# A change to a kernel

A Trainium2 kernel in raw Bass. Each change is traced through the code before it is run; then its result is given, and at the end why.

## The inputs

From the reference program:

~~~python
D_MODEL = 1024
BATCH = 1
SEQ = 256
DEPTH = 1
N_MEM = 256
SSD_EXPAND = 2
D_INNER = SSD_EXPAND * D_MODEL
SSD_HEAD_DIM = 64
SSD_HEADS = D_INNER // SSD_HEAD_DIM
SSD_GROUPS = 4
SSD_STATE = 128
CONV_WIDTH = 4
SSD_CHUNK = 128
XBC_DIM = D_INNER + 2 * SSD_GROUPS * SSD_STATE
MLA_HEADS = 16
QK_NOPE_DIM = 64
QK_ROPE_DIM = 32
QK_HEAD_DIM = QK_NOPE_DIM + QK_ROPE_DIM
V_HEAD_DIM = 64
Q_LORA_RANK = 384
KV_LORA_RANK = 256
ROPE_THETA = 10000.0
Q_BLOCK = 128
XA_HEADS = 4
XA_HEAD_DIM = D_MODEL // XA_HEADS
N_EXPERT_GROUPS = 4
EXPERTS_PER_GROUP = 8
N_EXPERTS = N_EXPERT_GROUPS * EXPERTS_PER_GROUP
TOP_K = 2
D_EXPERT = 256
RMS_EPS = 1e-6
IN_SPLITS = (D_INNER, XBC_DIM, SSD_HEADS, Q_LORA_RANK, KV_LORA_RANK, QK_ROPE_DIM, D_MODEL, D_MODEL)
IN_PROJ_DIM = D_INNER + XBC_DIM + SSD_HEADS + Q_LORA_RANK + KV_LORA_RANK + QK_ROPE_DIM + 2 * D_MODEL
PLE_DIM = 256
MIX_WIDTH = D_MODEL
HG_WIDTH = D_MODEL // 2
HG_HEADS = 4
HG_DK = HG_WIDTH // HG_HEADS
HG_CHUNK = 64
def setup_inputs(seed=0):
    out = dict(first_inputs(seed))
    for name, value in second_inputs(seed + 1).items():
        if name != "x":
            out[name + "_2"] = value
    return out
def setup_inputs(seed=0):
    import zlib
    import numpy as np
    out = dict(_drawn_inputs(seed))
    spreads = {}
    factors = {'ssd_norm': 3.183,
     'q_a_norm': 8.0,
     'kv_a_norm': 4.364,
     'norm_xattn': 5.792,
     'norm_mem': 3.575,
     'b_router_group': 22.523,
     'b_router_expert': 25.839,
     'hg_out_norm_2': 2.814,
     'norm_moe': 6.75,
     'sb_out_norm_2': 2.807}
    for name, (base, spread) in spreads.items():
        noise = np.random.default_rng([zlib.crc32(name.encode()), seed]).standard_normal(out[name].shape)
        drawn = base * np.exp(spread * noise) if base else spread * noise
        out[name] = jnp.asarray(drawn.astype(out[name].dtype))
    for name, factor in factors.items():
        out[name] = (out[name] * factor).astype(out[name].dtype)
    return out
~~~

## The kernel

This version passes the check below. Parts that the changes do not touch are left out, as marked.

~~~python
import numpy as np
import concourse.bass as bass
from concourse import mybir
F32 = mybir.dt.float32
F32R = mybir.dt.float32r
I32 = mybir.dt.int32
U8 = mybir.dt.uint8
ALU = mybir.AluOpType
ACT = mybir.ActivationFunctionType
AX = mybir.AxisListType
KB = 1024
NEG = -1.0e30
EPS = 1e-6
NRAW = 4
NSPL = 3
PIECE = 2048
CAP = 64
def flat(x):
    if x is None:
        return []
    if isinstance(x, list):
        return [t for y in x for t in flat(y)]
    return [x]
class Prog:
    ENGINES = ("pe", "act", "dve", "pool", "sp")
    def __init__(self, part):
        self.part = part
        self.q = {e: [] for e in self.ENGINES}
        self.held = {e: [] for e in self.ENGINES}
        self.count = {}
        self.table, self.tables = None, {}
    TABLES = {ACT.Ln: "natural_log_exp_and_others", ACT.Exp: "natural_log_exp_and_others",
              ACT.Silu: "silu_and_others", ACT.Sigmoid: "sigmoid_and_others", ACT.Sin: "silu_and_others"}
    def put(self, e, fn, after, chain=True):
        waits = flat(after) + self.held[e]
        self.held[e] = []
        if chain and e in ("act", "dve", "pool") and self.q[e]:
            waits.append((e, len(self.q[e]) - 1, self.part))
        self.q[e].append((fn, waits, None))
        return e, len(self.q[e]) - 1, self.part
    def dma(self, out, in_, sem, after=None, eng="sp"):
        waits = flat(after) + self.held[eng]
        self.held[eng] = []
        self.count[sem] = self.count.get(sem, 0) + 16
        self.q[eng].append((lambda e: e.dma_start(out, in_), waits, sem))
        return "dma", sem, self.count[sem]
    def last(self):
        return [(e, len(self.q[e]) - 1, self.part) for e in ("pe", "act", "dve", "pool") if self.q[e]]
    def barrier(self):
        for e in ("pe", "act", "dve", "pool"):
            self.held[e] += [t for t in self.last() if t[0] != e]
    def act(self, out, in_, func, after=None, chain=True, **kw):
        table = self.TABLES.get(func, self.table)
        if table != self.table:
            self.table = self.tables[len(self.q["act"])] = table
        return self.put("act", lambda e: e.activation(out, in_, func, **kw), after, chain)
    def tt(self, out, a, b, op, after=None, chain=True):
        return self.put("dve", lambda e: e.tensor_tensor(out, a, b, op), after, chain)
    def ts(self, out, a, s1, s2, op0, op1=None, after=None):
        if op1 is None:
            return self.put("dve", lambda e: e.tensor_scalar(out, a, s1, None, op0), after)
        return self.put("dve", lambda e: e.tensor_scalar(out, a, s1, s2, op0, op1), after)
    def stt(self, out, a, s, b, op0, op1, after=None):
        return self.put("dve", lambda e: e.scalar_tensor_tensor(out=out, in0=a, scalar=s, in1=b, op0=op0, op1=op1), after)
    def red(self, out, a, op, after=None):
        return self.put("dve", lambda e: e.tensor_reduce(out, a, AX.X, op), after)
    def copy(self, out, a, after=None):
        return self.put("dve", lambda e: e.tensor_copy(out, a), after)
    def mm(self, out, lhsT, rhs, start=True, stop=True, after=None, loose=False):
        return self.put("pe", lambda e: e.matmul(out, lhsT, rhs, start=start, stop=stop, skip_group_check=loose), after)
    def tr(self, out, in_, ident, after=None):
        return self.put("pe", lambda e: e.transpose(out, in_, ident), after)
    def emit(self, nc, sems):
        need = {e: set() for e in self.ENGINES}
        plans = {}
        for e in self.ENGINES:
            seen, plan = {}, []
            for fn, waits, sem in self.q[e]:
                best = {}
                for t in waits:
                    if t[0] != "dma" and t[2] != self.part:
                        continue
# ... lines 83 to 97 left out
        for e, n, _ in self.last():
            need[e].add(n)
        value = {}
        for e in self.ENGINES:
            n, value[e] = 0, {}
            for i in sorted(need[e]):
                n += 1
                value[e][i] = n
        def run(e, eng):
            for i, (fn, todo, sem) in enumerate(plans[e]):
                if e == "act" and i in self.tables:
                    eng.preload_act_table_set(self.tables[i])
                for key, n in todo:
                    if isinstance(key, str):
                        eng.wait_ge(sems[key + self.part], value[key][n])
                    else:
                        eng.wait_ge(sems[key[1]], n)
                ins = fn(eng)
                if sem is not None:
                    ins.then_inc(sems[sem], 16)
                elif i in need[e]:
                    ins.then_inc(sems[e + self.part], 1)
            for key, n, _ in self.last():
                eng.wait_ge(sems[key + self.part], value[key][n])
        return run
class Weights:
    def __init__(self, P, raw, hi, lo, seq):
        self.P, self.raw, self.hi, self.lo, self.seq = P, raw, hi, lo, seq
        self.base, self.slots = 0, len(hi)
        self.rec = []
        self.nload = self.nsplit = self.i = 0
        self.limit = len(seq) if seq is not None else 0
        self.split_tok, self.load_tok, self.free_tok = {}, {}, {}
    def _load(self, j):
        views, n = self.seq[j][:2]
        s = j % NRAW
        tok = None
        for off, a, b, v in views:
            dst = self.raw[s][:, off:off + a * b].rearrange("p (a b) -> p a b", a=a) if len(views) == 1 else None
            if dst is None:
                tot = sum(x[2] for x in views)
                dst = self.raw[s][:, 0:a * tot].rearrange("p (a b) -> p a b", a=a)[:, :, off:off + b]
            tok = self.P.dma(dst, v, f"w{s}", after=self.split_tok.get(j - NRAW))
        self.load_tok[j] = tok
    def _split(self, j):
        n, maps = self.seq[j][1:]
        s, d = j % NRAW, (j - self.base) % self.slots
        raw, hi, lo = self.raw[s], self.hi[d], self.lo[d]
        for dst, src in maps or [(lambda x: x[:, 0:n], lambda x: x[:, 0:n])]:
            t = self.P.act(dst(hi), src(raw), ACT.Copy, after=[self.load_tok[j], self.free_tok.get(j - self.slots)], chain=False)
            self.split_tok[j] = self.P.tt(dst(lo), src(raw), dst(hi).bitcast(F32), ALU.subtract,
                                          after=[t, self.load_tok[j], self.free_tok.get(j - self.slots)], chain=False)
    def ahead(self):
        while self.nsplit < self.limit and self.nsplit < self.i + self.slots and \
                (self.nsplit < self.slots or self.nsplit - self.slots in self.free_tok):
            while self.nload < len(self.seq) and self.nload <= self.nsplit:
                self._load(self.nload)
                self.nload += 1
            self._split(self.nsplit)
            self.nsplit += 1
        while self.nload < len(self.seq) and self.nload - NRAW < self.nsplit:
            self._load(self.nload)
            self.nload += 1
    def next(self, views, maps=None, out=None):
        kt, cols = views[0][1], sum(v[2] for v in views)
        n = kt * cols
        assert n <= PIECE
        self.rec.append((views, n, maps))
        if self.seq is None:
            i = self.i
            self.i += 1
            self.free_tok[i] = None
            d = 0
            tok = None
        else:
            i = self.i
            self.ahead()
            self.i += 1
            d = (i - self.base) % self.slots
            tok = self.split_tok[i]
        n = out or n
        assert n <= PIECE
        h = self.hi[d][:, 0:n].rearrange("p (a b) -> p a b", a=kt)
        l = self.lo[d][:, 0:n].rearrange("p (a b) -> p a b", a=kt)
        return h, l, tok, i
    def free(self, i, tok):
        self.free_tok[i] = tok
    def state(self):
        return self.nload, self.nsplit, self.i, dict(self.load_tok)
    def enter(self, P, state, limit, hi, lo):
        self.P, self.limit = P, limit
        self.nload, self.nsplit, self.i, load = state
        self.hi, self.lo, self.base, self.slots = hi, lo, self.i, len(hi)
        self.load_tok = dict(load)
        self.split_tok = {j: None for j in range(self.nsplit)}
        self.free_tok = {j: None for j in range(self.i)}
class Banks:
    def __init__(self, P, banks):
        self.P, self.banks, self.i = P, banks, 0
        self.tok = [None] * len(banks)
    def get(self, among=None):
        among = among or range(len(self.banks))
        among = list(among)
        b = among[self.i % len(among)]
        self.i += 1
        t, self.tok[b] = self.tok[b], None
        return b, self.banks[b], t
    def free(self, b, tok):
        self.tok[b] = flat(tok)
NCONST = 8
def constants():
    p = np.arange(128)
    ident = np.eye(128, dtype=np.float32)
# ... lines 211 to 224 left out
    cst = np.concatenate([ident, qk, sl, st, tri, perm, extra], axis=1)
    masks = np.zeros((128, 7, 128), np.float32)
    for i in range(7):
        L = 2 << i
        same = (p[:, None] // L) == (p[None, :] // L)
        masks[:, i, :] = same & ((p[:, None] % L) < L // 2) & ((p[None, :] % L) >= L // 2)
    reset = np.tile((np.arange(1024) % 64 != 0).astype(np.float32)[None, :], (128, 1))
    slots = np.concatenate([np.tile(np.arange(256, dtype=np.float32)[None, :], (128, 1)),
                            (128 * np.arange(16)[None, :] + p[:, None]).astype(np.float32)], axis=1)
    return {"c_slots": slots, "c_mat": cst, "c_masks": masks.reshape(128, 7 * 128), "c_reset": reset}
def program(nc, I, out, parts, mem, seq, bounds, taps=None):
    P = parts["start"]
    W = Weights(P, mem["raw"], mem["hi"][:NSPL], mem["lo"][:NSPL], seq)
    W.limit = bounds[0]
    B = Banks(P, mem["ps"])
    ends = []
    def enter(name, state, limit, count, more=0):
        nonlocal P
        P = parts[name]
        P.count = dict(count)
        W.enter(P, state, limit, mem["hi"][:NSPL + more], mem["lo"][:NSPL + more])
        B.P = P
        B.tok = [None] * len(B.banks)
        busy[0] = None
    def tap(name, ap, after):
        if taps is not None:
            t = P.dma(taps[name], ap, "taps", after=after)
            for e in ("pe", "act", "dve"):
                P.held[e].append(t)
    def kp(v, kt):
        return v.rearrange("(k p) n -> p k n", p=128)
    XUh, XUl, H, T8, T8b = mem["XUh"], mem["XUl"], mem["H"], mem["T8"], mem["T8b"]
    cst, ones = mem["cst"], mem["ones"]
    ident = cst[:, 0:128]
    n_qk, n_sl, n_st, tri, perm = (cst[:, 128 * i:128 * (i + 1)] for i in range(1, 6))
    invf, iota = cst[:, 768:769], cst[:, 776:808]
    masks = mem["masks"]
    vec = mem["vec"]
    small = mem["small"]
    R = mem["R"]
    xin = R("xin", [128, 2, 1024], F32, 0)
    vraw = R("vraw", [128, 2, 128], F32, 16 * KB)
    t_x = P.dma(xin[:, :, :], I["x"][0].rearrange("(t p) d -> p t d", p=128), "x")
    P.dma(cst[:, :], I["c_mat"], "const")
    vecs = [("conv_w", I["conv_w"].rearrange("o k (t p) -> (o k t) p", p=128), 96),
            ("conv_b", I["conv_b"].rearrange("o (t p) -> (o t) p", p=128), 24),
            ("norm_mix", I["norm_mix"].rearrange("o (t p) -> (o t) p", p=128), 8),
# ... lines 272 to 277 left out
            ("norm_final", I["norm_final"].rearrange("(t p) -> t p", p=128), 8)]
    vecs += [(n, I[n].rearrange("o (t p) -> (o t) p", p=128), k) for n, k in (
        ("attn_pre_norm_2", 8), ("hg_out_norm_2", 4), ("sb_out_norm_2", 4), ("attn_post_norm_2", 8),
        ("ffn_pre_norm_2", 8), ("ffn_post_norm_2", 8), ("hg_lower_gamma_2", 8))]
    col, at = {}, 0
    for name, view, n in vecs:
        assert at // 128 == (at + n - 1) // 128
        P.dma(vraw[at % 128:at % 128 + n, at // 128, :], view, "const")
        col[name] = vec[:, at:at + n]
        at += n
    nvec = at
    dtb, alog = small[:, 0:1], small[:, 1:2]
    dsk = small[:, 8:24]
    for c in range(4):
        P.dma(small[32 * c:32 * c + 32, 0:1], I["dt_bias"].rearrange("o h -> h o"), "const")
        P.dma(small[32 * c:32 * c + 32, 1:2], I["a_log"].rearrange("o h -> h o"), "const")
    d32 = small[:, 32:64]
    P.dma(d32, I["d_skip"].broadcast_to([128, 32]), "const")
    brt = mem["brt"]
    P.dma(brt[:, 0:4], I["b_router_group"].broadcast_to([128, 4]), "const")
    P.dma(brt[:, 4:36], I["b_router_expert"].broadcast_to([128, 32]), "const")
    posi = mem["posi"]
    P.dma(posi[:, :], I["positions"].broadcast_to([128, 256]), "const")
    mraw = R("mraw", [128, 896], F32, 24 * KB)
    P.dma(mraw[:, :], I["c_masks"], "const")
    t_c = ("dma", "const", "all")
    P.put("pool", lambda e: e.tensor_copy(masks[:, :], mraw[:, :]), [t_c])
    t_ones = P.put("pool", lambda e: e.memset(ones[:, :], 1.0), None)
    epsc = small[:, 2:3]
    t_eps = P.put("pool", lambda e: e.memset(epsc, EPS), None)
    if seq is not None:
        W.ahead()
    for j in range(2):
        t_dsk = P.copy(dsk[64 * j:64 * j + 64, :],
                       d32[64 * j:64 * j + 64, :].rearrange("p (i two) -> p two i", two=2)[:, j, :], after=[t_c])
    def split(h, l, src, after):
        t = P.act(h, src, ACT.Copy, after=after)
        return P.tt(l, src, h.bitcast(F32), ALU.subtract, after=[t] + flat(after))
    busy = [None]
    def norm(src, nt, D, gain, dst, after, ng=1):
        n, half = ng * nt, nt // 2 if nt % 4 == 0 else 0
        t = P.act(T8[:, 0:n, :], src[:, 0:n, :], ACT.Square, after=[after, busy[0]])
        for k in range(n):
            t_hg = P.act(T8b[:, k, :], src[:, k, :], ACT.Copy, scale=gain[:, k:k + 1])
        v = T8[:, 0:n, :].rearrange("p (g k) n -> p g k n", g=ng)
        if half:
            t = P.tt(v[:, :, 0:half, :], v[:, :, 0:half, :], v[:, :, half:nt, :], ALU.add, after=[t])
        b, ps, tf = B.get()
        m = half or nt
        for k in range(m):
            tm = P.mm(ps[:, 0:256 * ng], ones[:, :], v[:, :, k, :], k == 0, k == m - 1, after=[t, tf, t_ones])
        r = mem["rs"][:, 0:256 * ng]
        t = P.act(r, ps[:, 0:256 * ng], ACT.Ln, after=[tm, t_eps, busy[0]], scale=1.0 / D, bias=epsc)
        B.free(b, t)
        t = P.act(r, r, ACT.Exp, scale=-0.5)
        cuts = list(range(0, n, nt)) if ng > 1 else [0, n // 2] if n % 4 == 0 else [0]
        res = []
        for k0, k1 in zip(cuts, cuts[1:] + [n]):
            g = k0 // nt
            t2 = P.tt(dst[:, k0:k1, :], T8b[:, k0:k1, :], r[:, 256 * g:256 * g + 256].unsqueeze(1).broadcast_to([128, k1 - k0, 256]),
                      ALU.mult, after=[t, t_hg])
            res.append((k0, k1, t2))
        busy[0] = t2
        return res
    class Ready(list):
        pass
    def norm_split(src, nt, D, gain, h, l, after, ng=1):
        ready = Ready()
        for k0, k1, t in norm(src, nt, D, gain, T8b, after, ng):
            busy[0] = split(h[:, k0:k1, :], l[:, k0:k1, :], T8b[:, k0:k1, :], [t])
            ready += [busy[0]] * (k1 - k0)
        return ready
    def triple(ps, h, l, xh, xl, kt, first, last, after, k0=0, loose=False, hl=None):
        tiles = next((x for x in after if isinstance(x, Ready) and len(x) == kt), None)
        after = [x for x in after if x is not tiles]
        for k in range(kt):
            st, sp = first and k == 0, last and k == kt - 1
            t = tiles[k] if tiles else None
            P.mm(ps, h(k), xh(k), st, False, after=[after, t], loose=loose)
            P.mm(ps, h(k), xl(k), False, False, loose=loose)
            t = P.mm(ps, l(k), xh(k), False, sp, loose=loose)
        return t
    def linear(w, c0, ncol, xh, xl, kt, ready, evac, k_cols=256):
        for c in range(c0, c0 + ncol, k_cols):
            h, l, tw, i = W.next([(0, kt, k_cols, kp(w, kt)[:, :, c:c + k_cols])])
            b, ps, tf = B.get()
            nt = k_cols // 128
            for j in range(nt):
                t = triple(ps[:, 256 * j:256 * j + 256], lambda k: h[:, k, 128 * j:128 * j + 128],
                           lambda k: l[:, k, 128 * j:128 * j + 128], lambda k: xh[:, k, :], lambda k: xl[:, k, :],
                           kt, True, True, [tw, tf, ready])
            W.free(i, t)
            B.free(b, evac((c - c0) // 128, nt, ps[:, 0:256 * nt].rearrange("p (t n) -> p t n", t=nt), t))
    def linear_tok(w, c0, ncol, xh, xl, kt, ready, evac):
        for c in range(c0, c0 + ncol, 256):
            h, l, tw, i = W.next([(0, kt, 256, kp(w, kt)[:, :, c:c + 256])])
            b, ps, tf = B.get()
            for j in range(2):
                t = triple(ps[:, 256 * j:256 * j + 256], lambda k: xh[:, k, 128 * j:128 * j + 128],
                           lambda k: xl[:, k, 128 * j:128 * j + 128], lambda k: h[:, k, :], lambda k: l[:, k, :],
                           kt, True, True, [tw, tf, ready])
            W.free(i, t)
            B.free(b, evac(c - c0, ps[:, :].rearrange("p (t n) -> p t n", t=2), t))
    def transposes(dst, srcs, after):
        toks = []
        for g in range(0, len(srcs), 4):
            b, ps, tf = B.get()
            n = min(4, len(srcs) - g)
            for j in range(n):
                t = P.tr(ps[:, 128 * j:128 * j + 128], srcs[g + j], ident, after=[after, tf, t_c])
            t = P.copy(dst(g, n), ps[:, 0:128 * n].rearrange("p (a n) -> p a n", a=n), after=[t])
            B.free(b, t)
            toks.append(t)
        return toks[-1]
    b, ps, tf = B.get()
    t = P.tr(ps[:, 0:128], vraw[:, 0, :], ident, after=[t_c])
    t = P.tr(ps[0:128, 128:128 + nvec - 128], vraw[0:nvec - 128, 1, :], ident[0:nvec - 128, 0:nvec - 128], after=[t_c])
    t_vec = P.copy(vec[:, 0:nvec], ps[:, 0:nvec], after=[t])
    B.free(b, t_vec)
    toks = []
    for d0 in range(0, 8, 2):
        b, ps, tf = B.get()
        for j in range(4):
            t = P.tr(ps[:, 128 * j:128 * j + 128], xin[:, j % 2, (d0 + j // 2) * 128:(d0 + j // 2 + 1) * 128],
                     ident, after=[t_x, t_c, tf])
        t = P.copy(H[:, d0:d0 + 2, :], ps[:, :].rearrange("p (a n) -> p a n", a=2), after=[t])
        B.free(b, t)
    t_h = t
    t_u = norm_split(H, 8, 1024, col["norm_mix"], XUh[:, :, :], XUl[:, :, :], [t_h, t_vec])
    tap("u", T8b[:, :, :], t_u)
    cs = mem["cs"]
    ang, nn, tmp = T8[:, 0, :], T8[:, 1, :], T8[:, 2, :]
    t = P.copy(tmp, posi[:, :], after=[t_c, t_u])
    t = P.ts(ang, tmp, invf, None, ALU.mult)
    TWO = 2.0 * np.pi
    C1 = 6.28125
    C2 = float(np.float32(TWO - C1))
    C2 = float(np.float32(np.round((TWO - C1) * 2 ** 20) / 2 ** 20))
    C3 = float(np.float32(TWO - C1 - C2))
    MAGIC = 12582912.0
    for i, shift in ((0, np.pi / 2), (1, 0.0)):
        P.ts(nn, ang, 1.0 / TWO, shift / TWO, ALU.mult, ALU.add)
        P.ts(nn, nn, MAGIC, MAGIC, ALU.add, ALU.subtract)
        P.stt(tmp, nn, -C1, ang, ALU.mult, ALU.add)
        P.stt(tmp, nn, -C2, tmp, ALU.mult, ALU.add)
        P.stt(tmp, nn, -C3, tmp, ALU.mult, ALU.add)
        P.ts(tmp, tmp, float(np.float32(shift)), None, ALU.add)
        P.ts(tmp, tmp, float(np.float32(3.1415925)), float(np.float32(-3.1415925)), ALU.min, ALU.max)
        t = P.copy(cs[:, i, :], tmp)
    t_cs = P.act(cs[:, :, :], cs[:, :, :], ACT.Sin, after=[t])
    tap("cs", cs[:, :, :], t_cs)
    w_in = I["w_in"][0]
    xh, xl = XUh, XUl
    dtT, acT = R("dtT", [128, 256], F32, 20 * KB), R("acT", [128, 256], F32, 21 * KB)
    dtk = R("dtk", [128, 2, 2, 32], F32, 22 * KB)
    qa, ckv, kpe = R("qa", [128, 3, 256], F32, 10 * KB), R("ckv", [128, 2, 256], F32, 13 * KB), R("kpe", [128, 256], F32, 15 * KB)
    P.barrier()
    rep4 = [(lambda x: x[:, 0:1024].rearrange("p (k c d) -> p k c d", k=8, c=4),
             lambda x: x[:, 0:256].rearrange("p (k d) -> p k d", k=8).unsqueeze(2).broadcast_to([128, 8, 4, 32]))]
    h, l, tw, i = W.next([(0, 8, 32, kp(w_in, 8)[:, :, 5120:5152])], rep4, 1024)
    b, ps, tf = B.get()
    t = triple(ps[:, 0:256], lambda k: h[:, k, :], lambda k: l[:, k, :],
               lambda k: xh[:, k, :], lambda k: xl[:, k, :], 8, True, True, [tw, tf, t_u])
    W.free(i, t)
    s1, s2, s3 = T8[:, 4, :], T8[:, 5, :], T8[:, 6, :]
    t = P.ts(s1, ps[:, 0:256], dtb, None, ALU.add, after=[t, t_c])
    B.free(b, t)
    t = P.act(s2, s1, ACT.Abs, after=[t])
    t = P.act(s2, s2, ACT.Exp, after=[t], scale=-1.0)
    t = P.act(s3, s2, ACT.Ln, scale=1.0, bias=1.0)
    t_dt = P.stt(dtT[:, :], s1, 0.0, s3, ALU.max, ALU.add, after=[t])
    t = P.act(small[:, 3:4], alog, ACT.Exp, after=[t_c])
    t = P.ts(s1, dtT[:, :], small[:, 3:4], -1.0, ALU.mult, ALU.mult, after=[t])
    for c in range(2):
        t_ac = P.put("dve", lambda e, c=c: e.tensor_tensor_scan(
            acT[:, 128 * c:128 * c + 128], ones[:, 0:128], s1[:, 128 * c:128 * c + 128], 0.0, ALU.mult, ALU.add), [t_ones])
    b, ps, tf = B.get()
    for j, src in enumerate((dtT, acT)):
        for c in range(2):
            n = 2 * j + c
            t = P.tr(ps[:, 128 * n:128 * n + 128], src[:, 128 * c:128 * c + 128], ident, after=[tf, t_dt, t_ac])
    t_dtk = P.copy(dtk[:, :, :, :], ps[:, :].rearrange("p (a c n) -> p a c n", a=2, c=2)[:, :, :, 0:32], after=[t])
    B.free(b, t_dtk)
    tap("dtT", dtT[:, :], t_dtk)
    tap("acT", acT[:, :], t_dtk)
    dest = [(qa, 0), (qa, 1), (qa, 2), (ckv, 0), (ckv, 1)]
    def ev_lora(f, n, ps, t, base):
        for j in range(n):
            d, k = dest[base + j]
            t = P.copy(d[:, k, :], ps[:, j, :], after=[t])
        return t
    linear(w_in, 5152, 512, xh, xl, 8, t_u, lambda f, n, ps, t: ev_lora(f, n, ps, t, f))
    b, ps, tf = B.get()
    for j, (c, n, m) in enumerate(((5664, 128, None), (5792, 32, rep4))):
        h, l, tw, i = W.next([(0, 8, n, kp(w_in, 8)[:, :, c:c + n])], m, 1024)
        t = triple(ps[:, 256 * j:256 * j + 256], lambda k: h[:, k, :], lambda k: l[:, k, :],
                   lambda k: xh[:, k, :], lambda k: xl[:, k, :], 8, True, True, [tw, tf])
        W.free(i, t)
    t = P.copy(ckv[:, 1, :], ps[:, 0:256], after=[t])
    t_lora = P.copy(kpe[:, :], ps[:, 256:512], after=[t])
    B.free(b, t_lora)
    tap("qa", qa[:, :, :], t_lora)
    tap("kpe", kpe[:, :], t_lora)
    BT, CT = R("BT", [128, 4, 256], F32, 0), R("CT", [128, 4, 256], F32, 4 * KB)
    xs = R("xs", [128, 16, 256], F32, 24 * KB)
    xdt = R("xdt", [128, 2, 2048], F32, 40 * KB)
    Btok = R("Btok", [128, 4, 128], F32, 8 * KB)
    cw, cb = col["conv_w"], col["conv_b"]
    acc = T8b
    slot = [0]
    acc_tok = [None] * 4
    def ev_conv(ch, n, ps, t, put):
        toks = []
        for j in range(n):
            c = ch + j
            s = slot[0] % 4
            slot[0] += 1
            a = acc[:, s, :]
            t1 = P.act(a, ps[:, j, :], ACT.Identity, after=[t, t_vec, acc_tok[s]],
                       scale=cw[:, 72 + c:73 + c], bias=cb[:, c:c + 1])
            for k in range(3):
# ... lines 499 to 514 left out
    b, ps, tf = B.get()
# ... lines 516 to 529 left out
    M = R("M", [128, 2, 8, 128], F32, 64 * KB)
    CE = R("CE", [128, 8, 128], F32, 72 * KB)
# ... lines 532 to 535 left out
    for g in range(4):
# ... lines 537 to 554 left out
        b, ps, tf = B.get()
# ... lines 556 to 567 left out
        b, ps, tf = B.get()
# ... lines 569 to 571 left out
        for q in range(4):
# ... lines 573 to 581 left out
            i = 4 * g + q
            t_y = P.stt(xs[:, i, :], xs[:, i, :], dsk[:, i:i + 1], ps[:, 0:256], ALU.mult, ALU.add, after=[t_pe, t_dsk])
            B.free(b, t_y)
    tap("y", xs[:, :, :], t_y)
    sz = mem["T8b"]
    def ev_z(f, n, ps, t):
        s = (f // 2) % 2
        t = P.act(sz[:, 2 * s:2 * s + n, :], ps, ACT.Silu, after=[t, zt[s]])
        zt[s] = P.tt(xs[:, f:f + n, :], xs[:, f:f + n, :], sz[:, 2 * s:2 * s + n, :], ALU.mult, after=[t])
        return t
    zt = [t_y, t_y]
    linear(w_in, 0, 2048, xh, xl, 8, t_u, ev_z)
    t_z = zt[1]
    P.barrier()
    YAh, YAl = R("YAh", [128, 16, 256], F32R, 40 * KB), R("YAl", [128, 16, 256], F32R, 56 * KB)
    t_ya = Ready()
    for g in range(0, 16, 8):
        t_ya += norm_split(xs[:, g:g + 8, :], 4, 512, col["ssd_norm"][:, g:g + 8], YAh[:, g:g + 8, :], YAl[:, g:g + 8, :], [t_z], 2)
    G = R("G", [128, 8, 256], F32, 0)
    t_g = [None]
    def ev_gate(f, n, ps, t):
        t_g[0] = P.act(G[:, f:f + n, :], ps, ACT.Sigmoid, after=[t])
        return t_g[0]
    linear(w_in, 5824, 1024, xh, xl, 8, t_u, ev_gate)
    def ev_ssd(f, n, ps, t):
        t_g[0] = P.tt(G[:, f:f + n, :], G[:, f:f + n, :], ps, ALU.mult, after=[t, t_g0])
        return t_g[0]
# ... lines 609 to 630 left out
        b, ps, tf = B.get()
# ... lines 632 to 636 left out
        b, ps, tf = B.get()
# ... lines 638 to 666 left out
        src = qp[:, q, :] if q < 4 else kpe[:, :]
        b, ps, tf = B.get()
# ... lines 669 to 684 left out
    SC = 96.0 ** -0.5
# ... lines 686 to 729 left out
        b, ps, tf = B.get()
# ... lines 731 to 741 left out
    def ev_gate2(f, n, ps, t):
        t_g[0] = P.act(G2[:, f:f + n, :], ps, ACT.Sigmoid, after=[t])
        return t_g[0]
# ... lines 745 to 747 left out
    def ev_mla(f, n, ps, t):
        t = P.tt(G2[:, f:f + n, :], G2[:, f:f + n, :], ps, ALU.mult, after=[t, t_g0])
        P.tt(G[:, f:f + n, :], G[:, f:f + n, :], G2[:, f:f + n, :], ALU.add, after=[t_gs])
        t_g[0] = t_mx[0] = split(MXh[:, f:f + n, :], MXl[:, f:f + n, :], G[:, f:f + n, :], P.last())
        return t
    t_mx = [None]
    linear(I["w_mla_out"][0], 0, 1024, OAh, OAl, 8, t_oa, ev_mla)
    def ev_res(f, n, ps, t):
        t_g[0] = P.tt(H[:, f:f + n, :], H[:, f:f + n, :], ps, ALU.add, after=[t])
        return t_g[0]
# ... lines 758 to 764 left out
        b, ps, tf = B.get()
# ... lines 766 to 775 left out
    v2 = R("v2", [128, 2, 1024], F32, 64 * KB)
    def ev_to(dst):
        def ev(f, n, ps, t):
            t_g[0] = P.act(dst[:, f:f + n, :], ps, ACT.Copy, after=[t])
            return t_g[0]
        return ev
    def ev_tok(dst):
        def ev(c, ps, t):
            t_g[0] = P.act(dst[:, :, c:c + 256], ps, ACT.Copy, after=[t])
            return t_g[0]
        return ev
# ... lines 787 to 791 left out
    PXT = [R(f"PXT{j}", [128, 4, 256], F32, (24 + 4 * j) * KB) for j in range(2)]
    OXh, OXl = R("OXh", [128, 8, 256], F32R, 0), R("OXl", [128, 8, 256], F32R, 8 * KB)
    toks = []
# ... lines 795 to 819 left out
        b, ps, tf = B.get()
# ... lines 821 to 837 left out
    b, ps, tf = B.get()
# ... lines 839 to 845 left out
    tap("lg", lg[:, :, 0:36], t)
    def first_of(dst, v, mx, n, s):
        P.ts(dst, v, mx, None, ALU.is_equal)
        P.ts(s, dst, -1000.0, 1000.0, ALU.mult, ALU.add)
        P.tt(s, s, iota[:, 0:n], ALU.add)
        P.red(rt[:, 255:256], s, ALU.min)
        return P.ts(dst, iota[:, 0:n], rt[:, 255:256], None, ALU.is_equal)
# ... lines 853 to 864 left out
        gm, ng, gs, gw = (rt[:, i:i + 1] for i in range(0, 4))
# ... lines 866 to 886 left out
        P.ts(dn, w2, 1.0, None, ALU.add, after=[t])
# ... lines 888 to 896 left out
    b, ps, tf = B.get()
# ... lines 898 to 910 left out
    b, ps, tf = B.get()
# ... lines 912 to 916 left out
    b, ps, tf = B.get()
# ... lines 918 to 920 left out
    B.free(b, t)
    def gated(pfx, steps, xh, xl, ready, group):
        nb = 2 * group
        hs = [R(f"{pfx}hs{j}", [128, 2, 256], F32, (40 + 2 * j) * KB) for j in range(nb)]
# ... lines 925 to 973 left out
    def add_y(ys, t):
        for j in range(4):
            P.tt(H[:, 2 * j:2 * j + 2, :], H[:, 2 * j:2 * j + 2, :], ys[j], ALU.add, after=[t])
    def dense():
        for q in range(16):
            b, ps, tf = B.get()
            for j in range(2):
                e = 2 * q + j
                t2 = P.mm(ps[:, 256 * j:256 * j + 256], ident[0:32, e:e + 1].broadcast_to([32, 128]), combT[0:32, :], after=[t, tf])
            t_cb = P.act(CBt[:, 2 * q:2 * q + 2, :], ps[:, :].rearrange("p (a n) -> p a n", a=2), ACT.Copy, after=[t2])
            B.free(b, t_cb)
        add_y(*gated("moe", [(wg[e], wu[e], wd[e], CBt[:, e, :], t_cb) for e in range(32)], XUh, XUl, None, 2))
    def sparse():
        XTh, XTl = R("XTh", [128, 2, 1024], F32R, 0), R("XTl", [128, 2, 1024], F32R, 8 * KB)
        Pg = [R(f"Pg{i}", [128, 2, 256], F32R, (16 + 2 * i) * KB) for i in range(2)]
        PT = [R(f"PT_{i}", [128, 256], F32R, (20 + i) * KB) for i in range(2)]
# ... lines 990 to 1019 left out
        ready = {}
# ... lines 1021 to 1099 left out
        def leave(p, t):
            s = p % 2
            P.ts(eq[0][:, :], posrow[:, 0, :], sid[:, p:p + 1], None, ALU.is_equal)
            P.stt(PT[s][:, :], posrow[:, 1, :], sid[:, p:p + 1], eq[0][:, :], ALU.is_equal, ALU.add, after=[back[s]])
            for f in range(2):
                c = slice(512 * f, 512 * f + 512)
                td = split(Yh[s][:, c], Yl[s][:, c], dbanks[f][1][:, :], [t, back[s]])
                B.free(dbanks[f][0], td)
            return td
        def scatter(p, t):
            s = p % 2
            for d in range(8):
                ps = ybanks[d // 2][:, 256 * (d % 2):256 * (d % 2) + 256]
                c = slice(128 * d, 128 * d + 128)
                P.mm(ps, Yh[s][:, c], PT[s][:, :], p == 0 and d % 2 == 0, False, after=[t], loose=True)
                t2 = P.mm(ps, Yl[s][:, c], PT[s][:, :], False, p == 15, loose=True)
            back[s] = t2
            return t2
        def step():
            if not work:
                return
            try:
                next(work[0])
            except StopIteration:
                work.pop()
# ... lines 1125 to 1172 left out
    sv_ = R("sv", [128, 2, 512], F32, 24 * KB)
    def ev_f(dst, func):
        def ev(f, n, ps, t):
            t_g[0] = P.act(dst[:, f:f + n, :], ps, func, after=[t])
            return t_g[0]
        return ev
# ... lines 1179 to 1206 left out
    P.stt(a(e2), a(hz), 0.0, a(e1), ALU.min, ALU.subtract, after=[t])
# ... lines 1208 to 1215 left out
    P.tt(a(e3), a(e3), a(e2), ALU.add, after=[t])
# ... lines 1217 to 1225 left out
        b, ps, tf = B.get()
# ... lines 1227 to 1231 left out
    for lv in range(8):
        L = 2 << lv
        m = L // 2
        X = Xs[lv % 2]
# ... lines 1236 to 1281 left out
        b, ps, tf = B.get()
# ... lines 1283 to 1296 left out
    Z = R("Z", [128, 4, 384], F32, 36 * KB)
# ... lines 1298 to 1323 left out
        b, ps, tf = B.get()
# ... lines 1325 to 1335 left out
    linear(I["w_out_2"][0], 0, 1024, MIh, MIl, 8, t_mi, ev_to(mx))
    def post(src, gain, after):
        for k0, k1, t in norm(src, 8, 1024, gain, T8b, after):
            busy[0] = t = P.tt(H[:, k0:k1, :], H[:, k0:k1, :], T8b[:, k0:k1, :], ALU.add)
        return t
# ... lines 1341 to 1357 left out
    b, ps, tf = B.get()
# ... lines 1359 to 1367 left out
    def ev_ple(f, n, ps, t):
        t = P.tt(pg[:, f:f + n, :], pg[:, f:f + n, :], ps, ALU.mult, after=[t, t_pg])
        t_g[0] = P.tt(H[:, f:f + n, :], H[:, f:f + n, :], pg[:, f:f + n, :], ALU.add, after=[t_h])
        return t
# ... lines 1372 to 1383 left out
def build(nc, I, out, taps=None):
    base = (nc.sbuf_base + 63) // 64 * 64
    at = [base]
    used = set()
    def sb(name, shape, dt, offset=None):
        n = 1
        for s in shape[1:]:
            n *= s
        n *= 1 if dt == U8 else 4
        if offset is None:
            offset = at[0]
            at[0] += (n + 63) // 64 * 64
        return nc.alloc_sbuf_tensor_at(name, shape, dt, offset=offset)
    mem = {"sb": sb}
# ... lines 1398 to 1402 left out
    for name, part in (("T8", "hi"), ("T8b", "lo")):
        offset = at[0]
        mem[name] = sb(name, [128, 8, 256], F32)
        mem[part].append(sb(f"w{part}3", [128, PIECE], F32R, offset))
    mem["cst"] = sb("cst", [128, 896], F32)
    mem["ones"] = sb("ones", [128, 128], F32)
    mem["masks"] = sb("masks", [128, 896], U8)
    mem["vec"] = sb("vec", [128, 256], F32)
# ... lines 1411 to 1413 left out
    mem["cs"] = sb("cs", [128, 2, 256], F32)
# ... lines 1415 to 1421 left out
    def R(name, shape, dt, offset):
        if name not in made:
            n = 4
            for s in shape[1:]:
                n *= s
            assert offset + n <= size, (name, offset + n, size)
            made[name] = sb(name, shape, dt, rbase + offset)
        return made[name]
    mem["R"] = R
    mem["posi"] = R("posi", [128, 256], I32, 18 * KB)
    mem["ps"] = [nc.alloc_psum_tensor(f"ps{i}", [128, 512], F32) for i in range(8)]
# ... lines 1433 to 1437 left out
    sems = {n: nc.alloc_semaphore(f"s_{n}") for n in [e + n for n in names for e in Prog.ENGINES[:4]] + sorted(total)}
    runs = {n: p.emit(nc, sems) for n, p in parts.items()}
    flag = mem["flag"]
    def run(name, e):
        runs["start"](name, e)
        most = e.value_load(flag[0:1, 0:1])
        with e.If(most > CAP):
            runs["dense"](name, e)
        with e.If(most <= CAP):
            runs["sparse"](name, e)
        runs["end"](name, e)
    with nc.Block() as block:
        @block.tensor
        def _(e):
            run("pe", e)
        @block.scalar
        def _(e):
            run("act", e)
        @block.vector
        def _(e):
            run("dve", e)
        @block.gpsimd
        def _(e):
            run("pool", e)
        @block.sync
        def _(e):
            run("sp", e)
            for n in ("out", "taps"):
                if n in total:
                    e.wait_ge(sems[n], total[n])
def kernel(**inputs):
    import concourse.bacc as bacc
    from concourse.bass_utils import run_bass_kernel_spmd
    nc = bacc.Bacc("TRN2", target_bir_lowering=False, num_devices=1)
    arrays = {f"in_{k}": np.ascontiguousarray(v) for k, v in inputs.items()}
    arrays.update({f"in_{k}": v for k, v in constants().items()})
    aps = {k[3:]: nc.dram_tensor(k, a.shape, mybir.dt.from_np(a.dtype), kind="ExternalInput").ap() for k, a in arrays.items()}
    out = nc.dram_tensor("out_0", (1, 256, 1024), F32, kind="ExternalOutput").ap()
    build(nc, aps, out)
    r = run_bass_kernel_spmd(nc, [arrays], core_ids=[0])
    return r.results[0]["out_0"]
~~~

## The check

Each version is built for the chip and then run in the instruction-level simulator with its race detector on. The run must end, and the outputs must be finite and agree with the reference within bounds. A version can fail by a data race, a semaphore race, a deadlock, NaN or inf, wrong values, a read of memory that it has not written, or a refusal by the build. The simulator fills memory that was never written with NaN and refuses most reads of bytes that still belong to an earlier tile.

## Change 1, to the kernel above

~~~diff
--- before.py
+++ after.py
@@ -27,6 +27,7 @@
         self.part = part
         self.q = {e: [] for e in self.ENGINES}
         self.held = {e: [] for e in self.ENGINES}
+        self.end = {}
         self.count = {}
         self.table, self.tables = None, {}
     TABLES = {ACT.Ln: "natural_log_exp_and_others", ACT.Exp: "natural_log_exp_and_others",
@@ -34,8 +35,9 @@
     def put(self, e, fn, after, chain=True):
         waits = flat(after) + self.held[e]
         self.held[e] = []
-        if chain and e in ("act", "dve", "pool") and self.q[e]:
-            waits.append((e, len(self.q[e]) - 1, self.part))
+        if chain and e in ("act", "dve", "pool") and e in self.end:
+            waits.append((e, self.end[e], self.part))
+        self.end[e] = len(self.q[e])
         self.q[e].append((fn, waits, None))
         return e, len(self.q[e]) - 1, self.part
     def dma(self, out, in_, sem, after=None, eng="sp"):
@@ -45,7 +47,7 @@
         self.q[eng].append((lambda e: e.dma_start(out, in_), waits, sem))
         return "dma", sem, self.count[sem]
     def last(self):
-        return [(e, len(self.q[e]) - 1, self.part) for e in ("pe", "act", "dve", "pool") if self.q[e]]
+        return [(e, self.end[e], self.part) for e in ("pe", "act", "dve", "pool") if e in self.end]
     def barrier(self):
         for e in ("pe", "act", "dve", "pool"):
             self.held[e] += [t for t in self.last() if t[0] != e]
@@ -265,7 +267,7 @@
     xin = R("xin", [128, 2, 1024], F32, 0)
     vraw = R("vraw", [128, 2, 128], F32, 16 * KB)
     t_x = P.dma(xin[:, :, :], I["x"][0].rearrange("(t p) d -> p t d", p=128), "x")
-    P.dma(cst[:, :], I["c_mat"], "const")
+    t_id = P.dma(cst[:, :], I["c_mat"], "ident", eng="act")
     vecs = [("conv_w", I["conv_w"].rearrange("o k (t p) -> (o k t) p", p=128), 96),
             ("conv_b", I["conv_b"].rearrange("o (t p) -> (o t) p", p=128), 24),
             ("norm_mix", I["norm_mix"].rearrange("o (t p) -> (o t) p", p=128), 8),
@@ -282,7 +284,7 @@
     col, at = {}, 0
     for name, view, n in vecs:
         assert at // 128 == (at + n - 1) // 128
-        P.dma(vraw[at % 128:at % 128 + n, at // 128, :], view, "const")
+        t_v = P.dma(vraw[at % 128:at % 128 + n, at // 128, :], view, "vecs", eng="act" if len(col) % 2 else "sp")
         col[name] = vec[:, at:at + n]
         at += n
     nvec = at
@@ -300,21 +302,18 @@
     P.dma(posi[:, :], I["positions"].broadcast_to([128, 256]), "const")
     mraw = R("mraw", [128, 896], F32, 24 * KB)
     P.dma(mraw[:, :], I["c_masks"], "const")
-    t_c = ("dma", "const", "all")
+    t_c = [t_id, ("dma", "const", "all")]
     P.put("pool", lambda e: e.tensor_copy(masks[:, :], mraw[:, :]), [t_c])
     t_ones = P.put("pool", lambda e: e.memset(ones[:, :], 1.0), None)
     epsc = small[:, 2:3]
     t_eps = P.put("pool", lambda e: e.memset(epsc, EPS), None)
     if seq is not None:
         W.ahead()
-    for j in range(2):
-        t_dsk = P.copy(dsk[64 * j:64 * j + 64, :],
-                       d32[64 * j:64 * j + 64, :].rearrange("p (i two) -> p two i", two=2)[:, j, :], after=[t_c])
     def split(h, l, src, after):
         t = P.act(h, src, ACT.Copy, after=after)
         return P.tt(l, src, h.bitcast(F32), ALU.subtract, after=[t] + flat(after))
     busy = [None]
-    def norm(src, nt, D, gain, dst, after, ng=1):
+    def norm_steps(res, src, nt, D, gain, dst, after, ng=1):
         n, half = ng * nt, nt // 2 if nt % 4 == 0 else 0
         t = P.act(T8[:, 0:n, :], src[:, 0:n, :], ACT.Square, after=[after, busy[0]])
         for k in range(n):
@@ -322,6 +321,7 @@
         v = T8[:, 0:n, :].rearrange("p (g k) n -> p g k n", g=ng)
         if half:
             t = P.tt(v[:, :, 0:half, :], v[:, :, 0:half, :], v[:, :, half:nt, :], ALU.add, after=[t])
+        yield
         b, ps, tf = B.get()
         m = half or nt
         for k in range(m):
@@ -330,22 +330,29 @@
         t = P.act(r, ps[:, 0:256 * ng], ACT.Ln, after=[tm, t_eps, busy[0]], scale=1.0 / D, bias=epsc)
         B.free(b, t)
         t = P.act(r, r, ACT.Exp, scale=-0.5)
+        yield
         cuts = list(range(0, n, nt)) if ng > 1 else [0, n // 2] if n % 4 == 0 else [0]
-        res = []
         for k0, k1 in zip(cuts, cuts[1:] + [n]):
             g = k0 // nt
             t2 = P.tt(dst[:, k0:k1, :], T8b[:, k0:k1, :], r[:, 256 * g:256 * g + 256].unsqueeze(1).broadcast_to([128, k1 - k0, 256]),
                       ALU.mult, after=[t, t_hg])
             res.append((k0, k1, t2))
         busy[0] = t2
+    def norm(*args):
+        res = []
+        finish(norm_steps(res, *args))
         return res
     class Ready(list):
         pass
-    def norm_split(src, nt, D, gain, h, l, after, ng=1):
-        ready = Ready()
-        for k0, k1, t in norm(src, nt, D, gain, T8b, after, ng):
+    def norm_split_steps(ready, src, nt, D, gain, h, l, after, ng=1):
+        res = []
+        yield from norm_steps(res, src, nt, D, gain, T8b, after, ng)
+        for k0, k1, t in res:
             busy[0] = split(h[:, k0:k1, :], l[:, k0:k1, :], T8b[:, k0:k1, :], [t])
             ready += [busy[0]] * (k1 - k0)
+    def norm_split(*args):
+        ready = Ready()
+        finish(norm_split_steps(ready, *args))
         return ready
     def triple(ps, h, l, xh, xl, kt, first, last, after, k0=0, loose=False, hl=None):
         tiles = next((x for x in after if isinstance(x, Ready) and len(x) == kt), None)
@@ -357,6 +364,19 @@
             P.mm(ps, h(k), xl(k), False, False, loose=loose)
             t = P.mm(ps, l(k), xh(k), False, sp, loose=loose)
         return t
+    side = []
+    def advance():
+        if side:
+            try:
+                next(side[0])
+            except StopIteration:
+                side.pop(0)
+    def finish(gen=None):
+        if gen is not None:
+            for _ in gen:
+                pass
+        while gen is None and side:
+            advance()
     def linear(w, c0, ncol, xh, xl, kt, ready, evac, k_cols=256):
         for c in range(c0, c0 + ncol, k_cols):
             h, l, tw, i = W.next([(0, kt, k_cols, kp(w, kt)[:, :, c:c + k_cols])])
@@ -368,6 +388,7 @@
                            kt, True, True, [tw, tf, ready])
             W.free(i, t)
             B.free(b, evac((c - c0) // 128, nt, ps[:, 0:256 * nt].rearrange("p (t n) -> p t n", t=nt), t))
+            advance()
     def linear_tok(w, c0, ncol, xh, xl, kt, ready, evac):
         for c in range(c0, c0 + ncol, 256):
             h, l, tw, i = W.next([(0, kt, 256, kp(w, kt)[:, :, c:c + 256])])
@@ -378,54 +399,34 @@
                            kt, True, True, [tw, tf, ready])
             W.free(i, t)
             B.free(b, evac(c - c0, ps[:, :].rearrange("p (t n) -> p t n", t=2), t))
+            advance()
     def transposes(dst, srcs, after):
         toks = []
         for g in range(0, len(srcs), 4):
             b, ps, tf = B.get()
             n = min(4, len(srcs) - g)
             for j in range(n):
-                t = P.tr(ps[:, 128 * j:128 * j + 128], srcs[g + j], ident, after=[after, tf, t_c])
+                t = P.tr(ps[:, 128 * j:128 * j + 128], srcs[g + j], ident, after=[after, tf, t_id])
             t = P.copy(dst(g, n), ps[:, 0:128 * n].rearrange("p (a n) -> p a n", a=n), after=[t])
             B.free(b, t)
             toks.append(t)
         return toks[-1]
-    b, ps, tf = B.get()
-    t = P.tr(ps[:, 0:128], vraw[:, 0, :], ident, after=[t_c])
-    t = P.tr(ps[0:128, 128:128 + nvec - 128], vraw[0:nvec - 128, 1, :], ident[0:nvec - 128, 0:nvec - 128], after=[t_c])
-    t_vec = P.copy(vec[:, 0:nvec], ps[:, 0:nvec], after=[t])
-    B.free(b, t_vec)
-    toks = []
     for d0 in range(0, 8, 2):
         b, ps, tf = B.get()
         for j in range(4):
             t = P.tr(ps[:, 128 * j:128 * j + 128], xin[:, j % 2, (d0 + j // 2) * 128:(d0 + j // 2 + 1) * 128],
-                     ident, after=[t_x, t_c, tf])
+                     ident, after=[t_x, t_id, tf])
         t = P.copy(H[:, d0:d0 + 2, :], ps[:, :].rearrange("p (a n) -> p a n", a=2), after=[t])
         B.free(b, t)
     t_h = t
+    b, ps, tf = B.get()
+    t_v = [t_id, ("dma", "vecs", "all")]
+    t = P.tr(ps[:, 0:128], vraw[:, 0, :], ident, after=[t_v])
+    t = P.tr(ps[0:128, 128:128 + nvec - 128], vraw[0:nvec - 128, 1, :], ident[0:nvec - 128, 0:nvec - 128])
+    t_vec = P.copy(vec[:, 0:nvec], ps[:, 0:nvec], after=[t])
+    B.free(b, t_vec)
     t_u = norm_split(H, 8, 1024, col["norm_mix"], XUh[:, :, :], XUl[:, :, :], [t_h, t_vec])
     tap("u", T8b[:, :, :], t_u)
-    cs = mem["cs"]
-    ang, nn, tmp = T8[:, 0, :], T8[:, 1, :], T8[:, 2, :]
-    t = P.copy(tmp, posi[:, :], after=[t_c, t_u])
-    t = P.ts(ang, tmp, invf, None, ALU.mult)
-    TWO = 2.0 * np.pi
-    C1 = 6.28125
-    C2 = float(np.float32(TWO - C1))
-    C2 = float(np.float32(np.round((TWO - C1) * 2 ** 20) / 2 ** 20))
-    C3 = float(np.float32(TWO - C1 - C2))
-    MAGIC = 12582912.0
-    for i, shift in ((0, np.pi / 2), (1, 0.0)):
-        P.ts(nn, ang, 1.0 / TWO, shift / TWO, ALU.mult, ALU.add)
-        P.ts(nn, nn, MAGIC, MAGIC, ALU.add, ALU.subtract)
-        P.stt(tmp, nn, -C1, ang, ALU.mult, ALU.add)
-        P.stt(tmp, nn, -C2, tmp, ALU.mult, ALU.add)
-        P.stt(tmp, nn, -C3, tmp, ALU.mult, ALU.add)
-        P.ts(tmp, tmp, float(np.float32(shift)), None, ALU.add)
-        P.ts(tmp, tmp, float(np.float32(3.1415925)), float(np.float32(-3.1415925)), ALU.min, ALU.max)
-        t = P.copy(cs[:, i, :], tmp)
-    t_cs = P.act(cs[:, :, :], cs[:, :, :], ACT.Sin, after=[t])
-    tap("cs", cs[:, :, :], t_cs)
     w_in = I["w_in"][0]
     xh, xl = XUh, XUl
     dtT, acT = R("dtT", [128, 256], F32, 20 * KB), R("acT", [128, 256], F32, 21 * KB)
@@ -451,15 +452,6 @@
     for c in range(2):
         t_ac = P.put("dve", lambda e, c=c: e.tensor_tensor_scan(
             acT[:, 128 * c:128 * c + 128], ones[:, 0:128], s1[:, 128 * c:128 * c + 128], 0.0, ALU.mult, ALU.add), [t_ones])
-    b, ps, tf = B.get()
-    for j, src in enumerate((dtT, acT)):
-        for c in range(2):
-            n = 2 * j + c
-            t = P.tr(ps[:, 128 * n:128 * n + 128], src[:, 128 * c:128 * c + 128], ident, after=[tf, t_dt, t_ac])
-    t_dtk = P.copy(dtk[:, :, :, :], ps[:, :].rearrange("p (a c n) -> p a c n", a=2, c=2)[:, :, :, 0:32], after=[t])
-    B.free(b, t_dtk)
-    tap("dtT", dtT[:, :], t_dtk)
-    tap("acT", acT[:, :], t_dtk)
     dest = [(qa, 0), (qa, 1), (qa, 2), (ckv, 0), (ckv, 1)]
     def ev_lora(f, n, ps, t, base):
         for j in range(n):
@@ -478,6 +470,39 @@
     B.free(b, t_lora)
     tap("qa", qa[:, :, :], t_lora)
     tap("kpe", kpe[:, :], t_lora)
+    b, ps, tf = B.get()
+    for j, src in enumerate((dtT, acT)):
+        for c in range(2):
+            n = 2 * j + c
+            t = P.tr(ps[:, 128 * n:128 * n + 128], src[:, 128 * c:128 * c + 128], ident, after=[tf, t_dt, t_ac])
+    t_dtk = P.copy(dtk[:, :, :, :], ps[:, :].rearrange("p (a c n) -> p a c n", a=2, c=2)[:, :, :, 0:32], after=[t])
+    B.free(b, t_dtk)
+    tap("dtT", dtT[:, :], t_dtk)
+    tap("acT", acT[:, :], t_dtk)
+    for j in range(2):
+        t_dsk = P.copy(dsk[64 * j:64 * j + 64, :],
+                       d32[64 * j:64 * j + 64, :].rearrange("p (i two) -> p two i", two=2)[:, j, :], after=[t_c])
+    cs = mem["cs"]
+    ang, nn, tmp = T8[:, 0, :], T8[:, 1, :], T8[:, 2, :]
+    t = P.copy(tmp, posi[:, :], after=[t_c, t_u])
+    t = P.ts(ang, tmp, invf, None, ALU.mult)
+    TWO = 2.0 * np.pi
+    C1 = 6.28125
+    C2 = float(np.float32(TWO - C1))
+    C2 = float(np.float32(np.round((TWO - C1) * 2 ** 20) / 2 ** 20))
+    C3 = float(np.float32(TWO - C1 - C2))
+    MAGIC = 12582912.0
+    for i, shift in ((0, np.pi / 2), (1, 0.0)):
+        P.ts(nn, ang, 1.0 / TWO, shift / TWO, ALU.mult, ALU.add)
+        P.ts(nn, nn, MAGIC, MAGIC, ALU.add, ALU.subtract)
+        P.stt(tmp, nn, -C1, ang, ALU.mult, ALU.add)
+        P.stt(tmp, nn, -C2, tmp, ALU.mult, ALU.add)
+        P.stt(tmp, nn, -C3, tmp, ALU.mult, ALU.add)
+        P.ts(tmp, tmp, float(np.float32(shift)), None, ALU.add)
+        P.ts(tmp, tmp, float(np.float32(3.1415925)), float(np.float32(-3.1415925)), ALU.min, ALU.max)
+        t = P.copy(cs[:, i, :], tmp)
+    t_cs = P.act(cs[:, :, :], cs[:, :, :], ACT.Sin, after=[t])
+    tap("cs", cs[:, :, :], t_cs)
     BT, CT = R("BT", [128, 4, 256], F32, 0), R("CT", [128, 4, 256], F32, 4 * KB)
     xs = R("xs", [128, 16, 256], F32, 24 * KB)
     xdt = R("xdt", [128, 2, 2048], F32, 40 * KB)
~~~

### Trace

1. The hunks, in order.
   - `Prog` gains `self.end`, the index of the last non-DMA entry per engine. `put` chains on it and `last` reports it.
   - The `c_mat` load moves to the ACT queue with semaphore `ident`.
   - The `vraw` loads use semaphore `vecs` and alternate between SP and ACT.
   - `t_c` becomes a list.
   - The two `dsk` copies move down.
   - `norm` and `norm_split` become generators drained by wrappers; `side`, `advance` and `finish` are new.
   - `transposes` waits on `t_id`.
   - The H transposes now precede the `vraw` transposes, so banks 0 to 3 and bank 4 swap roles.
   - The `dtk` transposes and the `cs` computation (T8 planes 0 to 2, `posi`) move after the `kpe` evacuation.

2. `self.end`. With DMAs on the ACT queue, entry 0 is the `ident` DMA and the next entries are the odd `vecs` DMAs. In `run`, an entry with a semaphore name increments that semaphore, and `elif i in need[e]` never fires for it. Could a chain wait name a DMA index? `self.end[e] = len(self.q[e])` is set only in `put`, just before the append, so it names the new entry. The first ACT compute entry has no `end`, so it has no chain wait. `last()` uses the same index both in the `need` loop and in the final waits, so every waited value has an increment. The table key `len(self.q["act"])` is also the index of the next append. No hang comes from here.

3. Semaphores. `ident` gets one DMA, so its count is 16 and the token is `("dma","ident",16)`. `vecs` gets increments from two queues, and its only wait is "all". The Trainium skill's page on DMA says that intermediate values do not tell which bytes have landed. Here the full total is awaited, so completion order between SP and ACT is immaterial. Resolution of "all" is in the left-out part of `emit`; the printed `self.count[sem]` holds the total for each name. Semaphore allocation covers `sorted(total)`, whose construction is also left out. `flat` expands the list form of `t_c`, since each printed use is inside `after`. Tuples stay whole.

4. ACT-issued DMAs. The page on DMA lists ACT as an HWDGE issuer. These are plain fp32 copies with no cast, so they are legal. Their waits are empty, because `held["act"]` is empty then. No cycle with the weight loads can form, because the ACT DMAs wait for nothing.

5. First PE work. `B.get()` gives banks 0, 1, 2, 3 to H with `tf` None. Each transpose waits `t_x` and `t_id`, which are the xin and ident bytes. Bank 4 goes to `vraw`, again with `tf` None, so omitting `tf` drops nothing. The first `vraw` transpose waits on `ident` and all of `vecs`. The second has no wait. Is it ordered with the DMAs? The PE stream executes the first one's wait before it reaches the second, so the data has landed. The copy into `vec` waits on the last transpose, and matmul-class instructions complete in order.

6. `norm` by hand for the first call: n=8, half=4. The Square waits on `t_h` and `t_vec`, so the scale reads of `vec` in the T8b loop follow on the chained ACT queue. The bank is 5, with four matmuls. Ln and Exp follow, then cuts [0,4] append (0,4,t2) and (4,8,t2). `finish` consumes the generator through both yields, and `norm_split_steps` then splits and fills Ready to length 8. `busy[0]` ends in the same state as before. `finish` is defined after `norm` in the text; is it bound at the first call? The first call is the `t_u` line, after `finish`. Every printed call passes arguments by position. Calls on left-out lines cannot be checked against `*args`. `side` is never appended to, so `advance()` does nothing.

7. Waits removed with the early blocks. The DVE once waited on `const` in the `dsk` copy and PE in its first transpose. What reads constants before a new wait? DVE first runs the weight splits, the H copies, the vec copy and norm, none reading const data. The first const read on DVE is `dtb`, which has `after=[t, t_c]`. On ACT it is `alog`, with `after=[t_c]`. `epsc` and `ones` come from Pool with `t_eps` and `t_ones`. PE reads `ident`, covered by `t_id`, which covers all of `cst`. The closing lines are the `t_c` waits at `dtb` and `alog`.

8. Banks after the move. The dt triple takes 6, `linear` takes 7 and 0, `kpe` takes 1 and `dtk` takes 2. Bank 0's `tf` is the first H copy and bank 1's the second; both triples pass `tf`. Bank 2's free token is the third H copy, and the `dtk` transposes pass `tf`. The `kpe` pair does not pass `t_u`, but PE has already executed those waits in the dt triple. No bank is touched by two engines unordered.

9. Late reads in the R area. `posi` sits at 18 to 19 KiB. Writers between the read's old place and its new one: `dtT` 20 to 21, `acT` 21 to 22, `dtk` 22 to 22.5, `qa` 10 to 13, `ckv` 13 to 15, `kpe` 15 to 16. None meets `posi`. `BT`, `CT`, `Btok` and `xs` start at 0, 4, 8 and 24 KiB and are written later. `d32` is `small[:, 32:64]`; between, the code writes only `small[:, 3:4]`. `dsk` columns 8 to 23 are first printed as read in the y `stt`, which passes `t_dsk`.

10. `dtT` and `acT` must survive until the late transposes. Between them lie only writes to qa, ckv and kpe, which are disjoint. The transposes pass `t_dt` and `t_ac`. `s1` to `s3` are T8 planes 4 to 6, and `cs` uses planes 0 to 2. Those planes were last read by the norm's PE matmuls, ordered through Ln, Exp and `t_u` before the DVE writes.

11. Does later ACT or Pool work reuse T8 while the late `cs` arithmetic runs? The printed start of `ev_conv` writes T8b planes through `acc`, not T8. T8b was last read by the split on DVE, and P.barrier() gave ACT a wait on DVE's last entry, which is that one or later. The rest of `ev_conv` and the scan section are left out, so a T8 write there cannot be tested. DVE conv work itself follows `cs` in the chained queue.

12. Activation tables. Abs formerly ran under the silu set left by Sin; now it runs under `natural_log_exp_and_others`, set at norm's Ln. The Trainium skill, on activation LUTs, warns that a missing function gives silent garbage, but says abs, relu, copy and identity are in every set. Exp and Ln share the present set. Sin changes `self.table` to `silu_and_others` and registers a preload at its own index. Values are unchanged.

13. Pool and `mraw`. The mask copy waits on `t_c`. `xs` overlays `mraw` at 24 KiB, and its writers come after the barrier that makes the engines wait for Pool's last entry, a chained memset behind the copy. The overlay is ordered.

14. Weighing. No printed line shows a failure. The riskiest new access is the late read of `posi` beside the new lifetime of T8 planes 0 to 2. It closes on the 18 KiB offset and on `after=[t_c, t_u]`. What remains is unseen: keyword calls to `norm`, the "all" handling, and a T8 use in the conv or scan lines. The forecast is a pass.

Verdict before the run: it passes the check (chance of passing: 84 in 100).

### Result

The version passed the check.

## Why change 1 passed

A near version read memory that it had not written, or went out of bounds:

~~~text
RuntimeError: Attempt to read data for sbuf tensor posi_77 (id: 34) accessed memory that's potentially conflicting with
  - S0_96 (line 1421, 
~~~

From that version to this one:

~~~diff
--- before.py
+++ after.py
@@ -483,4 +483,25 @@
         t_dsk = P.copy(dsk[64 * j:64 * j + 64, :],
                        d32[64 * j:64 * j + 64, :].rearrange("p (i two) -> p two i", two=2)[:, j, :], after=[t_c])
+    cs = mem["cs"]
+    ang, nn, tmp = T8[:, 0, :], T8[:, 1, :], T8[:, 2, :]
+    t = P.copy(tmp, posi[:, :], after=[t_c, t_u])
+    t = P.ts(ang, tmp, invf, None, ALU.mult)
+    TWO = 2.0 * np.pi
+    C1 = 6.28125
+    C2 = float(np.float32(TWO - C1))
+    C2 = float(np.float32(np.round((TWO - C1) * 2 ** 20) / 2 ** 20))
+    C3 = float(np.float32(TWO - C1 - C2))
+    MAGIC = 12582912.0
+    for i, shift in ((0, np.pi / 2), (1, 0.0)):
+        P.ts(nn, ang, 1.0 / TWO, shift / TWO, ALU.mult, ALU.add)
+        P.ts(nn, nn, MAGIC, MAGIC, ALU.add, ALU.subtract)
+        P.stt(tmp, nn, -C1, ang, ALU.mult, ALU.add)
+        P.stt(tmp, nn, -C2, tmp, ALU.mult, ALU.add)
+        P.stt(tmp, nn, -C3, tmp, ALU.mult, ALU.add)
+        P.ts(tmp, tmp, float(np.float32(shift)), None, ALU.add)
+        P.ts(tmp, tmp, float(np.float32(3.1415925)), float(np.float32(-3.1415925)), ALU.min, ALU.max)
+        t = P.copy(cs[:, i, :], tmp)
+    t_cs = P.act(cs[:, :, :], cs[:, :, :], ACT.Sin, after=[t])
+    tap("cs", cs[:, :, :], t_cs)
     BT, CT = R("BT", [128, 4, 256], F32, 0), R("CT", [128, 4, 256], F32, 4 * KB)
     xs = R("xs", [128, 16, 256], F32, 24 * KB)
@@ -588,25 +609,4 @@
             B.free(b, t_y)
     tap("y", xs[:, :, :], t_y)
-    cs = mem["cs"]
-    ang, nn, tmp = T8[:, 0, :], T8[:, 1, :], T8[:, 2, :]
-    t = P.copy(tmp, posi[:, :], after=[t_c, t_u])
-    t = P.ts(ang, tmp, invf, None, ALU.mult)
-    TWO = 2.0 * np.pi
-    C1 = 6.28125
-    C2 = float(np.float32(TWO - C1))
-    C2 = float(np.float32(np.round((TWO - C1) * 2 ** 20) / 2 ** 20))
-    C3 = float(np.float32(TWO - C1 - C2))
-    MAGIC = 12582912.0
-    for i, shift in ((0, np.pi / 2), (1, 0.0)):
-        P.ts(nn, ang, 1.0 / TWO, shift / TWO, ALU.mult, ALU.add)
-        P.ts(nn, nn, MAGIC, MAGIC, ALU.add, ALU.subtract)
-        P.stt(tmp, nn, -C1, ang, ALU.mult, ALU.add)
-        P.stt(tmp, nn, -C2, tmp, ALU.mult, ALU.add)
-        P.stt(tmp, nn, -C3, tmp, ALU.mult, ALU.add)
-        P.ts(tmp, tmp, float(np.float32(shift)), None, ALU.add)
-        P.ts(tmp, tmp, float(np.float32(3.1415925)), float(np.float32(-3.1415925)), ALU.min, ALU.max)
-        t = P.copy(cs[:, i, :], tmp)
-    t_cs = P.act(cs[:, :, :], cs[:, :, :], ACT.Sin, after=[t])
-    tap("cs", cs[:, :, :], t_cs)
     sz = mem["T8b"]
     def ev_z(f, n, ps, t):
~~~

The place most easily broken is the late read of `posi`. It is an R-area buffer, `R("posi", [128, 256], I32, 18 * KB)`, so it holds bytes 18 to 19 KiB of R only until a later R tensor covers them.

The change moves `t = P.copy(tmp, posi[:, :], after=[t_c, t_u])` past the dt, lora and kpe work, but keeps it before the conv and SSD code. The tensors written in the work it moved past miss that range: `qa`, `ckv` and `kpe` fill 10 to 16 KiB, `dtT` and `acT` 20 to 22, `dtk` 22 to 22.5.

The near version ran the same block after `tap("y", xs[:, :, :], t_y)`. Its message says a read of `posi_77` met `S0_96`, so another tensor had taken those bytes. The allocation of `S0` is not printed; that it is SSD state written in the moved-over region is likely. Both hunks move only the `cs` block, so its position decides the result. A wait cannot restore overwritten positions. The rule comes from the code's fixed offsets and the message.

The DMAs put on the ACT queue hold because `self.end` is set only in `put`: chain and final waits never name a DMA entry, which `run` never makes increment the engine's own semaphore.

On a chip. No chip run of this version is shown, and a pass in the simulator leaves that open.

The trace in hindsight. The forecast was right. Step 9 decided it: it placed `posi` at 18 to 19 KiB and found every writer between the read's old place and its new one disjoint from it. Step 14 named that read as the riskiest access.

Step 1 is false in "banks 0 to 3 and bank 4 swap roles": formerly bank 0 held `vraw` and banks 1 to 4 held H, now banks 0 to 3 hold H and bank 4 holds `vraw`, so only 0 and 4 exchange.

Steps 3, 6 and 11 leaned on left-out lines for "all", unseen calls to `norm`, and T8 use in the conv or scan. The pass settles these for the simulator. The trace did not name `S0`, whose allocation is not printed.

To carry over. When a block that reads a buffer at a fixed offset in a shared area is moved later, list every tensor overlapping those bytes and check that the read still comes before the first write to any of them; a wait on the original load does not protect the bytes.
